# A change to a kernel

A Trainium2 kernel in Tile. Each change is traced through the code before it is run; then its result is given, and at the end why.

## The inputs

From the reference program:

~~~python
D_MODEL = 1024
BATCH = 1
SEQ = 512
DEPTH = 1
D_CONV = 1024
CONV_K = 31
D_RNN = 1280
LRU_HEADS = 16
LRU_BLOCK = D_RNN // LRU_HEADS
LRU_CONV_K = 4
LRU_C = 8.0
D_FF = ((int(math.ceil(8 * D_MODEL / 3)) + 255) // 256) * 256
IN_SPLITS = (2 * D_CONV, D_RNN, D_RNN, D_MODEL, D_MODEL)
D_IN = sum(IN_SPLITS)
EPS = 1e-6
kernel_name = "hybrid_conformer_conv_rglru_gated_block"
_drawn_inputs = setup_inputs
def setup_inputs(seed: int = 0) -> dict:
    key = jax.random.key(seed)
    ks = jax.random.split(key, 32)
    f32 = jnp.float32
    L = DEPTH
    def nrm(k, shape, fan_in, scale=1.0):
        return jax.random.normal(k, shape, f32) * (scale * fan_in ** -0.5)
    def small(k, shape, s=0.02):
        return jax.random.normal(k, shape, f32) * s
    x = jax.random.normal(ks[0], (BATCH, SEQ, D_MODEL), f32)
    a0 = jax.random.uniform(ks[16], (L, D_RNN), f32, 0.9, 0.999)
    lru_lambda = jnp.log(a0) - jnp.log1p(-a0)
    return {
        "x": x,
        "norm1_g": 1.0 + small(ks[1], (L, D_MODEL)),
        "w_in": nrm(ks[2], (L, D_MODEL, D_IN), D_MODEL),
        "b_in": small(ks[3], (L, D_IN)),
        "conv_dw_w": nrm(ks[4], (L, CONV_K, D_CONV), CONV_K),
        "conv_dw_b": small(ks[5], (L, D_CONV)),
        "conv_ln_g": 1.0 + small(ks[6], (L, D_CONV)),
        "conv_ln_b": small(ks[7], (L, D_CONV)),
        "conv_w_out": nrm(ks[8], (L, D_CONV, D_MODEL), D_CONV),
        "conv_b_out": small(ks[9], (L, D_MODEL)),
        "lru_conv_w": nrm(ks[10], (L, LRU_CONV_K, D_RNN), LRU_CONV_K),
        "lru_conv_b": small(ks[11], (L, D_RNN)),
        "lru_wa": nrm(ks[12], (L, LRU_HEADS, LRU_BLOCK, LRU_BLOCK), LRU_BLOCK),
        "lru_ba": small(ks[13], (L, D_RNN)),
        "lru_wx": nrm(ks[14], (L, LRU_HEADS, LRU_BLOCK, LRU_BLOCK), LRU_BLOCK),
        "lru_bx": small(ks[15], (L, D_RNN)),
        "lru_lambda": lru_lambda,
        "lru_w_out": nrm(ks[17], (L, D_RNN, D_MODEL), D_RNN),
        "w_mix_out": nrm(ks[18], (L, D_MODEL, D_MODEL), D_MODEL),
        "norm2_g": 1.0 + small(ks[19], (L, D_MODEL)),
        "ffn_w1": nrm(ks[20], (L, D_MODEL, D_FF), D_MODEL),
        "ffn_w3": nrm(ks[21], (L, D_MODEL, D_FF), D_MODEL),
        "ffn_w2": nrm(ks[22], (L, D_FF, D_MODEL), D_FF),
        "norm_f_g": 1.0 + small(ks[23], (D_MODEL,)),
    }
def setup_inputs(seed=0):
    import zlib
    import numpy as np
    out = dict(_drawn_inputs(seed))
    spreads = {}
    factors = {'norm1_g': 5.179,
     'b_in': 2.971,
     'conv_dw_b': 16.362,
     'conv_ln_g': 40.078,
     'conv_ln_b': 42.212,
     'conv_b_out': 30.379,
     'lru_conv_b': 11.073,
     'lru_ba': 41.321,
     'lru_bx': 35.742,
     'norm2_g': 16.303,
     'norm_f_g': 24.489}
    for name, (base, spread) in spreads.items():
        noise = np.random.default_rng([zlib.crc32(name.encode()), seed]).standard_normal(out[name].shape)
        drawn = base * np.exp(spread * noise) if base else spread * noise
        out[name] = __import__('jax').numpy.asarray(drawn.astype(out[name].dtype))
    for name, factor in factors.items():
        out[name] = (out[name] * factor).astype(out[name].dtype)
    return out
~~~

## The kernel

This version passes the check below.

~~~python
from contextlib import ExitStack
import concourse.bass as bass
import concourse.tile as tile
from concourse import mybir
from concourse.masks import make_identity
from concourse._compat import with_exitstack
F32 = mybir.dt.float32
F32R = mybir.dt.float32r
AF = mybir.ActivationFunctionType
ALU = mybir.AluOpType
P = 128
T = 512
D = 1024
DC = 1024
DR = 1280
DF = 2816
KC = 31
KL = 4
EPS = 1e-6
LRU_C = 8.0
NH, HB = 16, 80
NT = T // P
ND = D // P
NR = DR // P
NF = DF // P
SLOTS, SHORT, GATES = 59, 5, 6
RAW = 6
HL = 5
AHEAD = 4
WARM = 12
FEW, MANY = 32, 112
LAG = 12
PLAIN, FIRST = 0, (1, 2)
EARLY_SUMS, SUMS_AHEAD = 4, 3
SUMS_AT, SUMS_STEP, SUMS_LAG = 4, 3, 2
ROWS = [
    ("norm1_g", 8), ("b_in", 52), ("conv_dw_b", 8), ("conv_ln_g", 8), ("conv_ln_b", 8),
    ("conv_b_out", 8), ("lru_conv_b", 10), ("lru_ba", 10), ("lru_bx", 10),
    ("lru_lambda", 10), ("norm2_g", 8), ("lru_conv_w", 40),
    ("conv_dw_w", 248),
]
def gate_pieces():
    out = []
    for j in range(5):
        lo, hi = P * j, P * (j + 1)
        heads = range(lo // HB, (hi - 1) // HB + 1)
        main, runs, blocks, at = [], [], [], 0
        for h in heads:
            c0, c1 = max(lo, HB * h), min(hi, HB * (h + 1))
            main.append((c0 - lo, c1 - c0, c0 - lo, c1 - c0, h, c0 - HB * h, c0 - HB * h))
            for r0, r1 in ((HB * h, c0), (c1, HB * (h + 1))):
                if r1 > r0:
                    assert r0 // P == (r1 - 1) // P
                    runs.append((at, r1 - r0, r0 // P, r0 % P))
                    blocks.append((at, r1 - r0, c0 - lo, c1 - c0, h, r0 - HB * h, c0 - HB * h))
                    at += r1 - r0
        assert at == (112 if j % 2 else FEW)
        out.append((main, runs, blocks))
    return out
@with_exitstack
def tile_block(ctx, tc, a, out):
    nc = tc.nc
    pool = lambda name, bufs, **k: ctx.enter_context(tc.tile_pool(name=name, bufs=bufs, **k))
    consts = pool("consts", 1)
    raws = pool("raws", RAW)
    hls = pool("hls", HL)
    psum = pool("psum", 6, space=bass.MemoryType.PSUM)
    psum2 = pool("psum2", 2, space=bass.MemoryType.PSUM)
    def tiles(tag, bufs):
        p_ = pool(tag, bufs)
        return lambda name, dtype=F32: p_.tile([P, T], dtype, tag=tag, name=name)
    longt, shortt, gatet = tiles("long", SLOTS), tiles("short", SHORT), tiles("gate", GATES)
    def pairt(name, dtype=F32R):
        return longt(f"{name}h", dtype), longt(f"{name}l", dtype)
    def bank(name):
        return psum.tile([P, T], F32, tag="mm", name=name)
    def bank2(name):
        return psum2.tile([P, T], F32, tag="cv", name=name)
    vec, act, pe, pool_e = nc.vector, nc.scalar, nc.tensor, nc.gpsimd
    newest = {}
    def sub(eng, o, x, y):
        return eng.tensor_tensor(out=o, in0=x, in1=y, op=ALU.subtract)
    def split_to(h, l, full, eng, copy=act.copy):
        copy(h, full)
        last = sub(eng, l, full, h.bitcast(F32))
        if eng is pool_e:
            newest["sub"] = last.ins
        return h, l
    def split(name, full, eng, p_=None, copy=act.copy):
        p_ = p_ or pairt(name)
        return split_to(*p_, full, eng, copy)
    chunks = []
    held = {}
    emitted = [0]
    def wchunk(key, src, kt, cols, where="hl", lo=pool_e, after=None):
        chunks.append((key, src, kt, cols, where, lo, after))
    def emit_chunk():
        key, src, kt, cols, where, lo, after = chunks[emitted[0]]
        emitted[0] += 1
        n = kt * cols
        if where == "made":
            raw = src()
        else:
            raw = raws.tile([P, 1024], F32, tag="raw", name=f"raw_{key}")
        rv = raw[:, :n]
        if where == "made":
            pass
        elif callable(src):
            src(raw)
        else:
            newest["load"] = nc.sync.dma_start(rv.rearrange("p (k n) -> p k n", k=kt), src).ins
        if where != "long":
            hl = hls.tile([P, 2, 1024], F32R, tag="hl", name=f"hl_{key}")
            h, l = split_to(hl[:, 0, :n], hl[:, 1, :n], rv, lo)
            if after:
                after(rv, h)
            held[key] = (h.rearrange("p (k n) -> p k n", k=kt), l.rearrange("p (k n) -> p k n", k=kt))
        else:
            held[key] = [
                split_to(longt(f"{key}h{i}", F32R), longt(f"{key}l{i}", F32R), rv[:, i * T : (i + 1) * T], lo)
                for i in range(2)
            ]
    def emit_to(n):
        while emitted[0] < min(len(chunks), n):
            emit_chunk()
    def weights(key, ahead=AHEAD):
        i = next(i for i, c in enumerate(chunks) if c[0] == key)
        emit_to(i + 1 + ahead)
        return held.pop(key)
    w_in = a["w_in"][0].rearrange("(k p) n -> p k n", p=P)
    def w_in_chunk(m):
        wchunk(f"in{m}", w_in[:, :, m * P : (m + 1) * P], ND, P)
    GLU, RX, RG, GA, GB = 0, 16, 26, 36, 44
    pieces = gate_pieces()
    gate_view = lambda v: v.rearrange("p (g e n) -> p g e n", g=2, e=2)
    def gate_chunk(j):
        main, runs, blocks = pieces[j % 5]
        def load(raw):
            pool_e.memset(raw[:, :512], 0.0)
            v = gate_view(raw[:, :512])
            for gi, name in enumerate(("lru_wa", "lru_wx")):
                for ei, blk in ((0, main), (1, blocks)):
                    for r, nr, c, ncol, h, hr, hc in blk:
                        nc.sync.dma_start(v[r : r + nr, gi, ei, c : c + ncol], a[name][0, h + 8 * (j // 5), hr : hr + nr, hc : hc + ncol])
        def below(rv, h):
            if j % 5 % 2 == 0:
                x, y_ = (gate_view(v)[:, :, 1, :] for v in (rv, h))
                vec.tensor_copy(y_[FEW : 2 * FEW], x[:FEW])
                sub(pool_e, y_[2 * FEW : 3 * FEW], x[:FEW], y_[:FEW].bitcast(F32))
        wchunk(f"gate{j}", load, 1, 512, after=below)
    ORDER = """u0 u1 rx0 rx1 gb0 rx2 u2 g0 rx3 gb1 g1 u3 rx4 g2 gb2 r0 r1 u4 g3 rx5 rg0 g4 rx6 rg1 u5 r2 r3 g5 rx7
        gb3 rg2 rx8 g6 rg3 u6 r4 r5 g7 rx9 gb4 rg4 u7 g8 r6 r7 rg5 gb5 g9 rg6 gb6 r8 r9 rg7 gb7 ga0 rg8 ga1 rg9
        ga2 ga3 ga4 ga5 ga6 ga7""".split()
    ORDER = [(t.rstrip("0123456789"), int(t.lstrip("abcdefghijklmnopqrstuvwxyz"))) for t in ORDER]
    for kind, j in ORDER:
        if kind == "g":
            gate_chunk(j)
        elif kind == "u":
            w_in_chunk(GLU + j)
            w_in_chunk(GLU + 8 + j)
        elif kind != "r":
            w_in_chunk({"rx": RX, "rg": RG, "gb": GB, "ga": GA}[kind] + j)
    lru_out = a["lru_w_out"][0].rearrange("(k p) n -> p k n", p=P)
    for j in range(8):
        for hf in range(2):
            wchunk(f"lo{j}_{hf}", lru_out[:, 5 * hf : 5 * hf + 5, j * P : (j + 1) * P], 5, P, lo=vec)
    conv_out = a["conv_w_out"][0].rearrange("(k p) n -> p k n", p=P)
    for j in [0, 4, 1, 5, 2, 6, 3, 7]:
        wchunk(f"co{j}", conv_out[:, :, j * P : (j + 1) * P], ND, P, lo=vec)
    dram = ctx.enter_context(tc.tile_pool(name="dram", bufs=1, space=bass.MemoryType.DRAM))
    class Quartered:
        def __init__(self, name, w, kh, lo, parts=()):
            self.name, self.w, self.kh = name, w, kh
            self.parts = {n: [None] * kh for n in parts}
            kept = [n for n in ("t2", "t1", "t4", "t3") if n not in parts]
            self.sums = [dram.tile([P, len(kept) * T], F32, tag=f"{name}s_{k}", name=f"{name}s_{k}") for k in range(kh)]
            self.at = {}
            def quarter(n, k):
                if n[0] == "t":
                    return self.sums_at(n, k)
                i, h = int(n[1]) - 1, int(n[2]) - 1
                return w[:, k + kh * i, h * T : (h + 1) * T]
            def chunk(key, of):
                def load(raw_t):
                    for i, q in enumerate(of):
                        nc.sync.dma_start(raw_t[:, i * T : (i + 1) * T], quarter(*q))
                for i, q in enumerate(of):
                    self.at[q] = (f"{name}{key}", i)
                wchunk(f"{name}{key}", load, len(of), T, lo=lo)
            for p_ in (("b11", "t1", "b21"), ("t2", "t3", "b22"), ("t4",)):
                p_ = [n for n in p_ if n not in parts]
                for k in range(kh):
                    if len(p_) % 2 and k % 2 == 0:
                        chunk(f"{p_[-1]}_{k}", [(p_[-1], i) for i in (k, k + 1) if i < kh])
                    if len(p_) > 1:
                        chunk(f"{p_[0]}_{k}", [(n, k) for n in p_[:2]])
        def sums_at(self, n, k, c0=0, c1=T):
            at = T * [n_ for n_ in ("t2", "t1", "t4", "t3") if n_ not in self.parts].index(n)
            return self.sums[k][:, at + c0 : at + c1]
        def order(self):
            return [j for k in range(self.kh) for j in (k, k + self.kh)]
        def get(self, k, *names, ahead=AHEAD):
            out = []
            for n in names:
                if n in self.parts:
                    out.append(self.parts[n][k])
                    continue
                key, i = self.at[n, k]
                if key not in self.loaded:
                    self.loaded[key] = weights(key, ahead)
                h, l = self.loaded[key]
                out.append((h[:, i, :], l[:, i, :]))
            return out
        loaded = {}
        def make_sums(self, k):
            q = [raws.tile([P, 1024], F32, tag="raw", name=f"{self.name}ws{k}_{i}") for i in range(2)]
            for i, v in enumerate(q):
                nc.sync.dma_start(v, self.w[:, k + self.kh * i, :])
            (q11, q12), (q21, q22) = ((v[:, :T], v[:, T:]) for v in q)
            sub(vec, q22, q22, q12)
            sub(vec, q12, q12, q11)
            vec.tensor_tensor(out=q11, in0=q22, in1=q11, op=ALU.add)
            sub(vec, q21, q21, q11)
            for n, v in (("t1", q12), ("t2", q11), ("t3", q22), ("t4", q21)):
                if n in self.parts:
                    self.parts[n][k] = split(f"{self.name}{n}{k}", v, vec)
                else:
                    nc.sync.dma_start(self.sums_at(n, k), v)
    mixq = Quartered("mx", a["w_mix_out"][0].rearrange("(k p) n -> p k n", p=P), ND // 2, vec, ("t1", "t4"))
    w1 = a["ffn_w1"][0].rearrange("(k p) n -> p k n", p=P)
    w3 = a["ffn_w3"][0].rearrange("(k p) n -> p k n", p=P)
    KF = NF // 2
    def f_quarter(n, k, w_, c0, c1):
        c, j = 4 * (int(n[1]) - 1), k + KF * (int(n[2]) - 1)
        return w_[:, c + c0 : c + c1, j * P : (j + 1) * P]
    f_raw = {}
    def f_load(n, k):
        raw = raws.tile([P, 1024], F32, tag="raw", name=f"raw_f{n}_{k}")
        for i, w_ in enumerate((w1, w3)):
            nc.sync.dma_start(raw[:, i * T : (i + 1) * T].rearrange("p (k n) -> p k n", k=4), f_quarter(n, k, w_, 0, 4))
        f_raw[n, k] = raw
        return raw
    def f_sums(k):
        q11, q12, q21, q22 = (f_raw[n, k] for n in ("b11", "b12", "b21", "b22"))
        sub(pool_e, q22, q22, q12)
        sub(pool_e, q12, q12, q11)
        pool_e.tensor_tensor(out=q11, in0=q22, in1=q11, op=ALU.add)
        sub(pool_e, q21, q21, q11)
        for n, v in (("t1", q12), ("t2", q11), ("t3", q22), ("t4", q21)):
            f_raw[n, k] = v
    def f_chunk(n, k):
        def source():
            if n[0] == "t":
                return f_raw[n, k]
            if n == "b22":
                f_load("b12", k)
            return f_load(n, k)
        wchunk(f"f{n}_{k}", source, 8, P, "made", vec, (lambda rv, h: f_sums(k)) if n == "b22" else None)
    def plain_chunks(k):
        for j in (k, k + KF):
            wchunk(f"f1_{j}", w1[:, :, j * P : (j + 1) * P], ND, P, lo=vec)
            wchunk(f"f3_{j}", w3[:, :, j * P : (j + 1) * P], ND, P, lo=vec)
    for k in FIRST:
        f_chunk("b11", k)
        f_chunk("b21", k)
    plain_chunks(PLAIN)
    for k in range(KF):
        if k != PLAIN:
            for n in ("b22", "t2", "t1", "t3", "t4") if k in FIRST else ("b11", "b21", "b22", "t2", "t1", "t3", "t4"):
                f_chunk(n, k)
    outq = Quartered("o", a["ffn_w2"][0].rearrange("(k p) n -> p k n", p=P), NF // 2, vec)
    def make_out_sums():
        todo = [(k, c) for k in range(KF) for c in (0, 256)]
        sums_due = []
        n = 0
        while todo or sums_due:
            if sums_due and n >= sums_due[0][0]:
                sums_due.pop(0)[1]()
            if todo and n >= SUMS_AT and (n - SUMS_AT) % SUMS_STEP == 0:
                k, c = todo.pop(0)
                raw = raws.tile([P, 1024], F32, tag="raw", name=f"ows{k}_{c}")
                with tc.issue_after(newest["load"]):
                    for i in range(2):
                        nc.sync.dma_start(
                            raw[:, 512 * i : 512 * i + 512].rearrange("p (h n) -> p h n", h=2),
                            outq.w[:, k + KF * i, :].rearrange("p (h n) -> p h n", h=2)[:, :, c : c + 256],
                        )
                def sums(raw=raw, k=k, c=c):
                    q11, q12, q21, q22 = (raw[:, 256 * m : 256 * m + 256] for m in range(4))
                    with tc.issue_after(newest["sub"]):
                        sub(pool_e, q22, q22, q12)
                        sub(pool_e, q12, q12, q11)
                        pool_e.tensor_tensor(out=q11, in0=q22, in1=q11, op=ALU.add)
                        sub(pool_e, q21, q21, q11)
                        pool_e.dma_start(
                            outq.sums[k][:, :].rearrange("p (m n) -> p m n", m=4)[:, :, c : c + 256],
                            raw.rearrange("p (m n) -> p m n", m=4),
                        )
                sums_due.append((n + SUMS_LAG, sums))
            n += 1
            yield
    x2_kept = [[dram.tile([P, T], F32, tag=f"x2k{t}{h}", name=f"x2k{t}{h}") for h in range(2)] for t in range(NT)]
    n_rows = sum(n for _, n in ROWS)
    n_first = ROWS[0][1] + ROWS[1][1]
    par = consts.tile([P, n_rows], F32, name="par")
    row_at = lambda c: (0, c) if c < n_first else (1 + (c - n_first) // P, (c - n_first) % P)
    at, col, parts = 0, {}, []
    for name, n in ROWS:
        col[name] = at
        src = a[name]
        src = src.rearrange("l k (c p) -> (l k c) p", p=P) if len(src.shape) == 3 else src.rearrange("l (c p) -> (l c) p", p=P)
        done = 0
        while done < n:
            m = min(n - done, P - row_at(at + done)[1])
            parts.append((at + done, m, src[done : done + m, :]))
            done += m
        at += n
    rowt = [longt(f"rows{b}") for b in range(row_at(n_rows - 1)[0] + 1)]
    def load_rows(i):
        lo, m, src = parts[i]
        b, r = row_at(lo)
        nc.sync.dma_start(rowt[b][r : r + m, :P], src)
    x_nat = a["x"].rearrange("b (t p) d -> p (b t) d", p=P)
    xt = [[longt(f"x{t}{h}") for h in range(2)] for t in range(NT)]
    def load_x(t):
        for h in range(2):
            nc.sync.dma_start(xt[t][h], x_nat[:, t, h * T : (h + 1) * T])
    eps_t = consts.tile([P, 1], F32, name="eps_t")
    vec.memset(eps_t, EPS)
    warm = consts.tile([P, 1], F32, name="warm")
    act.activation(warm, eps_t, AF.Sqrt)
    ident = consts.tile([P, P], F32, name="ident")
    make_identity(nc, ident)
    ones = consts.tile([P, P], F32, name="ones")
    vec.memset(ones, 1.0)
    onesr = consts.tile([P, P], F32R, name="onesr")
    act.copy(onesr, ones)
    wp = bank2("warm")
    for _ in range(WARM):
        pe.matmul(wp[:, :P], ones, ones, start=True, stop=True)
    first = [i for i, (lo, _, _) in enumerate(parts) if lo < n_first]
    load_x(0)
    load_x(1)
    for i in first:
        load_rows(i)
    def rows_turned(c0, c1):
        pt = bank2(f"par_ps{c0}")
        for c in range(c0, c1, P):
            m = min(P, c1 - c)
            pe.transpose(pt[:, c - c0 : c - c0 + m], rowt[row_at(c)[0]][:m, :P], ident[:m, :m])
        vec.tensor_copy(par[:, c0:c1], pt[:, : c1 - c0])
    def pc(name, i):
        return par[:, col[name] + i : col[name] + i + 1]
    def mm3(ps, ws, xs, lo_last=False):
        n = 3 * len(ws)
        i = 0
        three = [((wh, xh), (wh, xl), (wl, xh)) for (wh, wl), (xh, xl) in zip(ws, xs)]
        if lo_last:
            three = [q[:2] for q in three] + [q[2:] for q in three]
        for l, r in (q for qs in three for q in qs):
            pe.matmul(ps, l, r, start=i == 0, stop=i == n - 1)
            i += 1
    def w_tiles(key, kt, ahead=AHEAD):
        h, l = weights(key, ahead)
        return [(h[:, k, :], l[:, k, :]) for k in range(kt)]
    stats = consts.tile([P, 3 * NT, 3], F32, name="stats")
    n_stats = [0]
    def rstd_begin(half, junk):
        i = n_stats[0]
        n_stats[0] += 1
        ss, r = stats[:, i, :2], stats[:, i, 2:3]
        act.activation(junk, half, AF.Square, accum_out=ss[:, 0:1])
        vec.tensor_scalar(out=ss[:, 0:1], in0=ss[:, 0:1], scalar1=1.0 / D, scalar2=EPS, op0=ALU.mult, op1=ALU.add)
        return ss, r
    def rstd_end(begun, half, junk):
        ss, r = begun
        act.activation(junk, half, AF.Square, accum_out=ss[:, 1:2])
        act.activation(r, ss[:, 1:2], AF.Sqrt, scale=1.0 / D, bias=ss[:, 0:1])
        vec.reciprocal(r, r)
        return r
    def rstd_of(halves, junk, between=None):
        begun = rstd_begin(halves[0], junk[0])
        if between:
            between()
        return rstd_end(begun, halves[1], junk[1])
    def turn_half(name, rows, gname, dest, hf, bk, some=range(ND)):
        cs = slice(hf * 256, hf * 256 + 256)
        for c in some:
            ps = bk[c % len(bk)](f"{name}{hf}{c}")
            for t in range(2):
                src = rows[2 * hf + t][c // 4][:, (c % 4) * P : (c % 4 + 1) * P]
                pe.transpose(ps[:, t * P : (t + 1) * P], src, ident)
            g = pc(gname, c)
            h, l = (v[:, cs] for v in dest[c])
            act.activation(h, ps[:, :256], AF.Copy, scale=g)
            last = vec.scalar_tensor_tensor(out=l, in0=ps[:, :256], scalar=g, in1=h.bitcast(F32), op0=ALU.mult, op1=ALU.subtract)
        return last.ins
    def parts_of(pair_tiles, cs=slice(0, T)):
        return [(h[:, cs], l[:, cs]) for h, l in pair_tiles]
    h1p = [pairt(f"h1{c}") for c in range(ND)]
    def norm1_rows(t):
        junk = [shortt(f"n1j{t}{h}") for h in range(2)]
        r = rstd_of(xt[t], junk)
        for h in range(2):
            vec.tensor_scalar(out=xt[t][h], in0=xt[t][h], scalar1=r, scalar2=None, op0=ALU.mult)
    HALVES = [slice(0, 256), slice(256, 512)]
    EARLY = 2
    EARLY_IN = [(GLU + j + 8 * o) for j in range(EARLY) for o in range(2)]
    early = []
    def early_mm(i, hf):
        m = EARLY_IN[i]
        if hf == 0:
            early.append((m, w_tiles(f"in{m}", ND, 0), bank(f"z{m}")))
        _, ws, ps = early[i]
        mm3(ps[:, HALVES[hf]], ws, parts_of(h1p, HALVES[hf]), lo_last=hf == 0)
    ET = mybir.EngineType
    with tc.manual_schedule(engines={ET.PE, ET.Activation, ET.DVE, ET.SP}):
        norm1_rows(0)
        norm1_rows(1)
        rows_turned(0, n_first)
        emit_to(1)
        turn_half("tx", xt, "norm1_g", h1p, 0, [bank, bank, bank, bank2])
        emit_to(2)
        load_x(2)
        load_x(3)
        norm1_rows(2)
        norm1_rows(3)
        emit_to(3)
        for i in range(len(parts)):
            if i not in first:
                load_rows(i)
        early_mm(0, 0)
        early_mm(1, 0)
        turn_half("tx", xt, "norm1_g", h1p, 1, [bank2, bank, bank])
        emit_to(4)
        early_mm(2, 0)
        early_mm(3, 0)
        rows_turned(n_first, n_rows)
        for i in range(4):
            early_mm(i, 1)
    h1 = parts_of(h1p)
    lam = par[:, col["lru_lambda"] : col["lru_lambda"] + NR]
    sm = consts.tile([P, 6, NR], F32, name="sm")
    ab, e, s, s2, po, c4 = (sm[:, i, :] for i in range(6))
    vec.tensor_scalar(out=e, in0=lam, scalar1=-1.0, scalar2=None, op0=ALU.mult)
    vec.tensor_tensor(out=ab, in0=lam, in1=e, op=ALU.max)
    vec.tensor_scalar(out=c4, in0=e, scalar1=0.0, scalar2=None, op0=ALU.max)
    act.activation(e, ab, AF.Exp, scale=-1.0)
    vec.tensor_scalar(out=s, in0=e, scalar1=2.0, scalar2=None, op0=ALU.add)
    vec.reciprocal(s, s)
    vec.tensor_tensor(out=s, in0=s, in1=e, op=ALU.mult)
    vec.tensor_tensor(out=s2, in0=s, in1=s, op=ALU.mult)
    n_terms = 9
    vec.tensor_scalar(out=po, in0=s2, scalar1=1.0 / (2 * n_terms - 1), scalar2=1.0 / (2 * n_terms - 3), op0=ALU.mult, op1=ALU.add)
    for k in range(n_terms - 3, -1, -1):
        vec.tensor_tensor(out=po, in0=po, in1=s2, op=ALU.mult)
        vec.tensor_scalar(out=po, in0=po, scalar1=1.0 / (2 * k + 1), scalar2=None, op0=ALU.add)
    vec.tensor_tensor(out=po, in0=po, in1=s, op=ALU.mult)
    vec.scalar_tensor_tensor(out=c4, in0=po, scalar=2.0, in1=c4, op0=ALU.mult, op1=ALU.add)
    c8 = consts.tile([P, NR], F32, name="c8")
    vec.tensor_scalar(out=c8, in0=c4, scalar1=-LRU_C / 2, scalar2=None, op0=ALU.mult)
    vec.tensor_scalar(out=c4, in0=c4, scalar1=-LRU_C / 4, scalar2=None, op0=ALU.mult)
    bh = consts.tile([P, 2, NR], F32, name="bh")
    for g, name in enumerate(("lru_ba", "lru_bx")):
        vec.tensor_scalar(out=bh[:, g, :], in0=par[:, col[name] : col[name] + NR], scalar1=0.5, scalar2=None, op0=ALU.mult)
    def b_in(m):
        return pc("b_in", m)
    ready = {m: ps for m, _, ps in early}
    def in_mm(m):
        if m in ready:
            return ready.pop(m)
        ws = w_tiles(f"in{m}", ND)
        ps = bank(f"z{m}")
        mm3(ps, ws, h1)
        return ps
    u = []
    un = []
    def dw(c, s):
        return pc("conv_dw_w", (KC - 1 - s) * 8 + c)
    def beside():
        tot = None
        for c0 in range(0, 8, 2):
            while len(u) < c0 + 2:
                yield
            cs = (c0, c0 + 1)
            acc = {}
            for c in cs:
                acc[c] = bank2(f"cv{c}")
                act.activation(acc[c], u[c], AF.Identity, scale=dw(c, 0), bias=pc("conv_dw_b", c))
            for s in range(1, KC):
                for c in cs:
                    vec.scalar_tensor_tensor(out=acc[c][:, s:], in0=u[c][:, : T - s], scalar=dw(c, s), in1=acc[c][:, s:], op0=ALU.mult, op1=ALU.add)
                    yield
            for c in cs:
                act.copy(u[c], acc[c])
                yield
        uc = u
        def column_mean(name, tot, scale):
            ps = bank2(f"{name}p")
            for i, v in enumerate(tot):
                pe.matmul(ps, onesr, v, start=i == 0, stop=i == 1)
            act.activation(ps, ps, AF.Copy, scale=scale)
            return ps
        def pause(n):
            for _ in range(n):
                yield
        tot = longt("lnmt")
        vec.tensor_tensor(out=tot, in0=uc[0], in1=uc[1], op=ALU.add)
        for c in range(2, 8):
            yield
            vec.tensor_tensor(out=tot, in0=tot, in1=uc[c], op=ALU.add)
        tot = split("lnms", tot, vec)
        yield from pause(LAG)
        mean = column_mean("lnm", tot, 1.0 / DC)
        yield
        tot = longt("lnvt")
        for c in range(8):
            sub(vec, uc[c], uc[c], mean)
            q = tot if c == 0 else shortt(f"sq{c}")
            act.activation(q, uc[c], AF.Square)
            yield
            if c:
                vec.tensor_tensor(out=tot, in0=tot, in1=q, op=ALU.add)
                yield
        tot = split("lnvs", tot, vec)
        yield from pause(LAG)
        rs = column_mean("lnv", tot, 1.0 / DC)
        act.activation(rs, rs, AF.Sqrt, bias=eps_t)
        vec.reciprocal(rs, rs)
        yield from pause(5)
        for c in range(8):
            vec.tensor_tensor(out=uc[c], in0=uc[c], in1=rs, op=ALU.mult)
            yield
            act.activation(uc[c], uc[c], AF.Silu, scale=pc("conv_ln_g", c), bias=pc("conv_ln_b", c))
            un.append(split(f"un{c}", uc[c], vec))
            yield
    side = beside()
    def run_beside(n):
        for _ in range(n):
            next(side, None)
    def glu(j):
        pv = in_mm(GLU + j)
        run_beside(6 if j > 1 else 0)
        pg = in_mm(GLU + 8 + j)
        sg = shortt(f"sg{j}")
        act.activation(sg, pg, AF.Sigmoid, bias=b_in(GLU + 8 + j))
        uj = longt(f"u{j}")
        vec.scalar_tensor_tensor(out=uj, in0=pv, scalar=b_in(GLU + j), in1=sg, op0=ALU.add, op1=ALU.mult)
        u.append(uj)
        run_beside(6 if j else 0)
    xb, xbp = [], []
    def rx(j):
        ps = in_mm(RX + j)
        act.activation(ps, ps, AF.Identity, bias=b_in(RX + j))
        o = longt(f"xb{j}")
        lw = lambda s: pc("lru_conv_w", (KL - 1 - s) * NR + j)
        act.activation(o, ps, AF.Identity, scale=lw(0), bias=pc("lru_conv_b", j))
        for s in range(1, KL):
            vec.scalar_tensor_tensor(out=o[:, s:], in0=ps[:, : T - s], scalar=lw(s), in1=o[:, s:], op0=ALU.mult, op1=ALU.add)
        xb.append(o)
        p_ = pairt(f"xb{j}")
        split(f"xb{j}", o, vec, p_)
        xbp.append(p_)
        ext_in(j)
    ext = {}
    def ext_in(i):
        g5, i5 = i - i % 5, i % 5
        for j5 in range(5):
            for at_, nr, tl, r0 in pieces[j5][1]:
                if tl != i5:
                    continue
                key = g5 + j5
                if key not in ext:
                    ext[key] = pairt(f"ext{key}") if j5 % 2 else (longt(f"ext{key}", F32R),)
                src = [v[r0 : r0 + nr, :].bitcast(F32) for v in xbp[i]]
                places = [(0, at_, 0), (1, at_, 1)] if j5 % 2 else [(0, at_ + FEW * k, k % 2) for k in range(3)]
                for d, at0, k in places:
                    nc.sync.dma_start(ext[key][d][at0 : at0 + nr, :].bitcast(F32), src[k])
    hs = xb
    def gates(j):
        hv, lv = (gate_view(v[:, 0, :]) for v in weights(f"gate{j}"))
        j5 = j % 5
        banks = []
        for g in range(2):
            ps = bank(f"g{j}_{g}")
            (wh, oh), (wl, ol) = ((v[:, g, 0, :], v[:, g, 1, :]) for v in (hv, lv))
            xh, xl = xbp[j]
            mms = [(wh, xh), (wh, xl), (wl, xh)]
            if j5 % 2:
                eh, el = ext[j]
                mms += [(l[:MANY], r[:MANY]) for l, r in ((oh, eh), (oh, el), (ol, eh))]
            else:
                mms.append((oh[: 3 * FEW], ext[j][0][: 3 * FEW]))
            for k, (l, r) in enumerate(mms):
                pe.matmul(ps, l, r, start=k == 0, stop=k == len(mms) - 1)
            banks.append(ps)
        r_, i_ = banks
        th = gatet(f"th{j}")
        act.activation(th, r_, AF.Tanh, scale=0.5, bias=bh[:, 0, j : j + 1])
        act.activation(i_, i_, AF.Tanh, scale=0.5, bias=bh[:, 1, j : j + 1])
        A = gatet(f"ea{j}")
        act.activation(A, th, AF.Exp, scale=c8[:, j : j + 1], bias=c8[:, j : j + 1])
        act.activation(r_, th, AF.Tanh, scale=c4[:, j : j + 1], bias=c4[:, j : j + 1])
        vec.scalar_tensor_tensor(out=r_, in0=A, scalar=1.0, in1=r_, op0=ALU.add, op1=ALU.mult)
        vec.scalar_tensor_tensor(out=xb[j], in0=i_, scalar=1.0, in1=xb[j], op0=ALU.add, op1=ALU.mult)
        vec.tensor_scalar(out=A, in0=r_, scalar1=1.0, scalar2=None, op0=ALU.add)
        vec.scalar_tensor_tensor(out=th, in0=A, scalar=1.0, in1=r_, op0=ALU.add, op1=ALU.mult)
        rec[j] = A, th
    rec = {}
    def recur(j):
        A, m2 = rec.pop(j)
        mu = bank(f"mu{j}")
        act.activation(mu, m2, AF.Sqrt, scale=-0.25)
        vec.tensor_tensor(out=mu, in0=xb[j], in1=mu, op=ALU.mult)
        vec.tensor_tensor_scan(xb[j], A, mu, 0.0, op0=ALU.mult, op1=ALU.add)
    sgb, sga = [None] * 8, [None] * 8
    def sig(base, j, dest, name):
        ps = in_mm(base + j)
        dest[j] = longt(f"{name}{j}")
        act.activation(dest[j], ps, AF.Sigmoid, bias=b_in(base + j))
    y = []
    def rg(j):
        ps = in_mm(RG + j)
        act.activation(ps, ps, AF.Gelu_apprx_tanh, bias=b_in(RG + j))
        vec.tensor_tensor(out=ps, in0=hs[j], in1=ps, op=ALU.mult)
        y.append(split(f"y{j}", ps, vec))
    sums_steps = make_out_sums()
    for kind, j in ORDER:
        next(sums_steps, None)
        if kind == "u":
            glu(j)
        elif kind == "rx":
            rx(j)
            run_beside(4)
        elif kind == "g":
            gates(j)
        elif kind == "r":
            recur(j)
        elif kind == "rg":
            rg(j)
            run_beside(6)
        elif kind == "gb":
            sig(GB, j, sgb, "sgb")
            run_beside(6)
        else:
            sig(GA, j, sga, "sga")
            run_beside(8)
    for j in range(8):
        ws = w_tiles(f"lo{j}_0", 5) + w_tiles(f"lo{j}_1", 5)
        ps = bank(f"yb{j}")
        mm3(ps, ws, y)
        vec.tensor_tensor(out=sgb[j], in0=ps, in1=sgb[j], op=ALU.mult)
        run_beside(8)
        next(sums_steps, None)
        if j in (2, 4, 6):
            mixq.make_sums(j // 2 - 1)
    yb = sgb
    run_beside(1000)
    for _ in sums_steps:
        pass
    add = lambda o, x, y: vec.tensor_tensor(out=o, in0=x, in1=y, op=ALU.add)
    LO, HI = HALVES
    class Sevenfold:
        def __init__(self, q):
            self.q, self.uv, self.ops = q, {}, {}
            self.name, self.kh = q.name, q.kh
        def tile(self, j, make):
            k, i = j % self.kh, j // self.kh
            if i == 0:
                self.uv[k] = longt(f"{self.name}u{k}"), longt(f"{self.name}v{k}")
            for dst, cs in zip(self.uv[k], HALVES):
                make(cs, dst[:, HALVES[i]])
            if i and self.name != "o":
                self.pair(k)
        def pair(self, k):
            n = self.name
            if k in self.ops:
                return
            ua, va = self.uv[k]
            u_ = split(f"{n}us{k}", ua, vec)
            s1 = shortt(f"{n}s1{k}")[:, LO]
            add(s1, va[:, LO], va[:, HI])
            sp = longt(f"{n}s1p{k}", F32R)
            split_to(sp[:, LO], sp[:, HI], s1, vec)
            e = (gatet if n == "o" and k < GATES else longt)(f"{n}e{k}")
            sub(vec, e[:, HI], ua[:, LO], va[:, LO])
            sub(vec, va[:, LO], s1, ua[:, LO])
            sub(vec, e[:, LO], ua[:, HI], va[:, LO])
            self.ops[k] = u_, sp, e, va
        def product(self, banks, i, x_, w_, start, stop, again=False):
            (xh, xl), (wh, wl) = x_, w_
            ts = slice(i * P, (i + 1) * P)
            for n, (l_, r_) in enumerate(((xh, wh), (xh, wl), (xl, wh))):
                pe.matmul(banks[i], l_[:, ts], r_, start=start and n == 0, stop=stop and n == 2, skip_group_check=again)
        def run(self, sums, begun, end):
            n, kh, get = self.name, self.kh, self.q.get
            quarter = lambda p_, cs: tuple(v[:, cs] for v in p_)
            plus = lambda t, h, b_: add(sums[t][h], b_, sums[t][h])
            late = []
            r1, r2, r5 = ([bank(f"{n}{r}{i}") for i in range(2)] for r in ("r1", "r2", "r5"))
            for k in range(kh):
                for kk in range(min(kh, k + 1 + SUMS_AHEAD)):
                    self.pair(kk)
                wb21, wb11, wt1 = get(k, "b21", "b11", "t1")
                u_, sp, e, va = self.ops[k]
                todo = [(r1, quarter(u_, LO), wb11), (r2, quarter(u_, HI), wb21), (r5, (sp[:, LO], sp[:, HI]), wt1)]
                ends = k == kh - 1
                order = [(r, i) for i in range(2) for r in (0, 1)] + [(2, 0), (2, 1)] if ends else [(r, i) for r in range(3) for i in range(2)]
                for r, i in order:
                    self.product(todo[r][0], i, *todo[r][1:], k == 0, ends)
                    if ends and r == 1:
                        plus(i, 0, r1[i])
                        plus(i, 0, r2[i])
                late.append((split(f"{n}eb{k}", e, vec), split(f"{n}vb{k}", va, vec)))
                if k == 0:
                    begun()
            r2, r7 = [bank(f"{n}r3{i}") for i in range(2)], [bank2(f"{n}r7{i}") for i in range(2)]
            def second(k, wb22, wt2, wt3):
                e, va = late[k]
                todo = [(r7, quarter(e, HI), wt3), (r1, quarter(va, LO), wt2), (r2, quarter(e, LO), wb22)]
                ends = k == kh - 1
                order = [(r, i) for i in range(2) for r in (1, 2)] + [(0, 0), (0, 1)] if ends else [(r, i) for r in range(3) for i in range(2)]
                for r, i in order:
                    self.product(todo[r][0], i, *todo[r][1:], r != 1 and k == 0, ends, r == 1)
            def third(i, ks):
                for k in ks:
                    self.product(r1, i, quarter(late[k][1], HI), *get(k, "t4"), False, k == kh - 1, True)
            for k in range(kh - 1):
                second(k, *get(k, "b22", "t2", "t3"))
                if k == 0:
                    for i in range(2):
                        plus(i, 1, r5[i])
                        plus(2 + i, 1, r5[i])
            act.activation(warm, late[-1][1][0][:, :1].bitcast(F32), AF.Sqrt, scale=0.0, bias=eps_t)
            last = get(kh - 1, "b22", "t2", "t3", ahead=AHEAD - 1)
            end(lambda: second(kh - 1, *last), plus, r1, r2, r7, third)
    m7 = Sevenfold(mixq)
    for n, j in enumerate(mixq.order()):
        ws = w_tiles(f"co{j}", ND)
        ps = bank(f"ya{j}")
        mm3(ps, ws, un)
        o = sga[j]
        vec.scalar_tensor_tensor(out=o, in0=ps, scalar=pc("conv_b_out", j), in1=o, op0=ALU.add, op1=ALU.mult)
        m7.tile(j, lambda cs, dst: add(dst, o[:, cs], yb[j][:, cs]))
        if n == 0:
            mixq.make_sums(3)
    x2 = [[longt(f"x2{t}{h}") for h in range(2)] for t in range(NT)]
    for t in range(NT):
        for h in range(2):
            nc.sync.dma_start(x2[t][h], x_nat[:, t, h * T : (h + 1) * T])
    h2p = [pairt(f"h2{c}") for c in range(ND)]
    xs = []
    def mix_end(second, plus, r1, r2, r7, third):
        sc = [[longt(f"xs{t}{h}") for h in range(2)] for t in range(NT)]
        xs.extend(sc)
        begun = [rstd_begin(x2[t][0], sc[t][0]) for t in range(2)]
        def scaled(t, h):
            r = rstd_end(begun[t], x2[t][h], sc[t][h])
            for i in range(2):
                vec.tensor_scalar(out=sc[t][i], in0=x2[t][i], scalar1=r, scalar2=None, op0=ALU.mult)
                nc.sync.dma_start(x2_kept[t][i][:, :], x2[t][i])
        with tc.manual_schedule(engines={ET.PE, ET.Activation, ET.DVE}):
            second()
            plus(0, 1, r1[0])
            plus(0, 1, r2[0])
            plus(2, 1, r1[0])
            plus(1, 1, r1[1])
            plus(1, 1, r2[1])
            plus(3, 1, r1[1])
            for t in range(2):
                scaled(t, 1)
            for i in range(2):
                third(i, range(2))
            for q in range(2):
                turn_half("th", xs, "norm2_g", h2p, 0, [bank], range(4 * q, 4 * q + 4))
                for i in range(2):
                    third(i, [2 + q])
            for i in range(2):
                plus(2 + i, 1, r7[i])
                plus(2 + i, 0, r7[i])
            begun.extend(rstd_begin(x2[t][1], sc[t][1]) for t in (2, 3))
            emit_to(emitted[0] + 1)
            for i in range(2):
                plus(2 + i, 0, r1[i])
            for t in (2, 3):
                scaled(t, 0)
    m7.run(x2, lambda: None, mix_end)
    o7 = Sevenfold(outq)
    def ffn_out(j, p1, p3):
        s_ = shortt(f"si{j}")
        act.activation(s_, p1, AF.Silu)
        o7.tile(j, lambda cs, dst: vec.tensor_tensor(out=dst, in0=s_[:, cs], in1=p3[:, cs], op=ALU.mult))
    def f_product(ps, k, x_, w_, again=False, ahead=AHEAD):
        h, l = weights(f"f{w_}_{k}", ahead)
        for i in range(2):
            for c, (xh, xl) in enumerate(x_):
                for m, (lw, rx_) in enumerate(((h, xh), (h, xl), (l, xh))):
                    pe.matmul(
                        ps[:, HALVES[i]], lw[:, 4 * i + c, :], rx_, start=not (again or i or c or m),
                        stop=bool(i and c == 3 and m == 2), skip_group_check=True,
                    )
    first = {}
    for k in FIRST:
        first[k] = bank(f"fr1_{k}"), bank(f"fr2_{k}")
        for i, (ps, w_) in enumerate(zip(first[k], ("b11", "b21"))):
            f_product(ps, k, parts_of(h2p[4 * i : 4 * i + 4], HALVES[0]), w_, ahead=0)
    turned = turn_half("th", xs, "norm2_g", h2p, 1, [bank2])
    h2 = parts_of(h2p)
    with tc.issue_after(turned):
        emit_to(emitted[0] + 3)
    f_in = {n: [] for n in ("a11", "a12", "a22", "s1", "s2", "s3", "s4")}
    def f_inputs():
        for k in range(4):
            a1, a2 = [longt(f"hf{c}") for c in (k, k + 4)]
            for v, c in ((a1, k), (a2, k + 4)):
                pool_e.tensor_tensor(out=v, in0=h2p[c][0].bitcast(F32), in1=h2p[c][1].bitcast(F32), op=ALU.add)
            g = [longt(f"hs{k}_{i}") for i in range(2)]
            s1, s2, s3, s4 = (v[:, cs] for v in g for cs in HALVES)
            add(s1, a1[:, HI], a2[:, HI])
            sub(vec, s2, s1, a1[:, LO])
            sub(vec, s3, a1[:, LO], a1[:, HI])
            sub(vec, s4, a2[:, LO], s2)
            s12, s34 = [split(f"hs{k}_{i}", v, vec) for i, v in enumerate(g)]
            for n, p_, cs in (
                ("a11", h2p[k], LO), ("a12", h2p[k + 4], LO), ("a22", h2p[k + 4], HI),
                ("s1", s12, LO), ("s2", s12, HI), ("s3", s34, LO), ("s4", s34, HI),
            ):
                f_in[n].append(tuple(v[:, cs] for v in p_))
    with tc.issue_after(turned):
        f_inputs()
    def begun(k, r1, r2):
        c11 = shortt(f"c11_{k}")
        act.copy(c11, r1)
        add(c11, r2, c11)
        u_, v_ = o7.uv[k] = longt(f"ou{k}"), longt(f"ov{k}")
        f_out(c11, u_[:, LO])
    def f_out(c, dst):
        act.activation(c[:, LO], c[:, LO], AF.Silu)
        vec.tensor_tensor(out=dst, in0=c[:, LO], in1=c[:, HI], op=ALU.mult)
    for k in FIRST:
        begun(k, *first[k])
    for j in (PLAIN, PLAIN + KF):
        p1, p3 = bank(f"f1_{j}"), bank(f"f3_{j}")
        mm3(p1, w_tiles(f"f1_{j}", ND), h2)
        mm3(p3, w_tiles(f"f3_{j}", ND), h2)
        ffn_out(j, p1, p3)
    def ffn_seven(k):
        def product(ps, x_, w_, again=False):
            f_product(ps, k, f_in[x_], w_, again)
        if k in FIRST:
            r1 = first[k][0]
        else:
            r1, r2 = bank(f"fr1_{k}"), bank2(f"fr2_{k}")
            product(r1, "a11", "b11")
            product(r2, "a12", "b21")
            begun(k, r1, r2)
        u_, v_ = o7.uv[k]
        r3, r5, r7 = bank(f"fr3_{k}"), bank2(f"fr5_{k}"), bank(f"fr7_{k}")
        product(r3, "s4", "b22")
        product(r1, "s2", "t2", True)
        q = shortt(f"q_{k}")
        act.copy(q, r1)
        product(r5, "s1", "t1")
        add(q, r5, q)
        c12 = shortt(f"c12_{k}")
        add(c12, r3, q)
        f_out(c12, u_[:, HI])
        product(r7, "s3", "t3")
        c21 = shortt(f"c21_{k}")
        act.copy(c21, r7)
        add(q, r7, q)
        f_out(q, v_[:, HI])
        product(r1, "a22", "t4", True)
        add(c21, r1, c21)
        f_out(c21, v_[:, LO])
    for k in range(KF):
        if k != PLAIN:
            ffn_seven(k)
        if k < EARLY_SUMS:
            o7.pair(k)
    x2 = [[longt(f"x2b{t}{h}") for h in range(2)] for t in range(NT)]
    gf = pairt("gf", F32)
    o_nat = out.rearrange("b (t p) d -> p (b t) d", p=P)
    def loads():
        for t in range(NT):
            for h in range(2):
                nc.sync.dma_start(x2[t][h], x2_kept[t][h][:, :])
        for h in range(2):
            nc.sync.dma_start(gf[h], a["norm_f_g"][h * T : (h + 1) * T].partition_broadcast(P))
    def finish(t, rest=None):
        h = 1 if rest else 0
        o = [shortt(f"of{t}{i}") for i in range(2)]
        def scaled(i):
            vec.tensor_tensor(out=o[i], in0=x2[t][i], in1=gf[i], op=ALU.mult)
        def between():
            scaled(h)
            if rest:
                rest()
            scaled(1 - h)
        r = rstd_of([x2[t][h], x2[t][1 - h]], [bank(f"jk{t}{i}") for i in range(2)], between)
        vec.tensor_scalar(out=o[1 - h], in0=o[1 - h], scalar1=r, scalar2=None, op0=ALU.mult)
        if t == 2:
            vec.tensor_scalar(out=o[h], in0=o[h], scalar1=r, scalar2=None, op0=ALU.mult)
        else:
            act.activation(o[h], o[h], AF.Copy, scale=r)
        for i in (1 - h, h):
            nc.sync.dma_start(o_nat[:, t, i * T : (i + 1) * T], o[i])
    def out_end(second, plus, r1, r2, r7, third):
        kh, hold = outq.kh, 3
        second()
        for i in range(2):
            plus(i, 1, r1[i])
            plus(i, 1, r2[i])
            plus(2 + i, 1, r1[i])
        for i in range(2):
            finish(i)
        for i in range(2):
            for h in (1, 0):
                plus(2 + i, h, r7[i])
        for k in range(kh - hold):
            for i in range(2):
                third(i, [k])
        for k in range(kh - hold, kh):
            outq.get(k, "t4")
        for i in range(2):
            def rest():
                third(i, range(kh - hold, kh))
                plus(2 + i, 0, r1[i])
            finish(2 + i, rest)
    o7.run(x2, loads, out_end)
_INS = [
    "x", "norm1_g", "w_in", "b_in", "conv_dw_w", "conv_dw_b", "conv_ln_g", "conv_ln_b",
    "conv_w_out", "conv_b_out", "lru_conv_w", "lru_conv_b", "lru_wa", "lru_ba", "lru_wx",
    "lru_bx", "lru_lambda", "lru_w_out", "w_mix_out", "norm2_g", "ffn_w1", "ffn_w3", "ffn_w2",
    "norm_f_g",
]
_OUTS = [((1, T, D), "float32")]
def kernel(**inputs):
    import numpy as _np
    import concourse.bacc as _bacc
    import concourse.tile as _tile
    from concourse import mybir as _mybir
    from concourse.bass_utils import run_bass_kernel_spmd as _run
    nc = _bacc.Bacc("TRN2", target_bir_lowering=False, num_devices=1)
    arrays, args = {}, {}
    for name in _INS:
        arr = _np.ascontiguousarray(inputs[name])
        arrays[f"in_{name}_dram"] = arr
        args[name] = nc.dram_tensor(f"in_{name}_dram", arr.shape, _mybir.dt.from_np(arr.dtype), kind="ExternalInput").ap()
    outs = [
        nc.dram_tensor(f"out_{i}_dram", shape, _mybir.dt.from_np(_np.dtype(dtype)), kind="ExternalOutput").ap()
        for i, (shape, dtype) in enumerate(_OUTS)
    ]
    with _tile.TileContext(nc) as tc:
        tile_block(tc, args, outs[0])
    r = _run(nc, [arrays], core_ids=[0])
    return r.results[0]["out_0_dram"]
~~~

## The check

Each version is built for the chip and then run in the instruction-level simulator with its race detector on. The run must end, and the outputs must be finite and agree with the reference within bounds. A version can fail by a data race, a semaphore race, a deadlock, NaN or inf, wrong values, a read of memory that it has not written, or a refusal by the build. The simulator fills memory that was never written with NaN and refuses most reads of bytes that still belong to an earlier tile. Tile gives a tile its slot at its first write; tiles of one tag take their slots in the order in which the code first writes them, while other ready work may be reordered; a deadlock over slots is found when the kernel is built. The race detector takes semaphore waits and drains, with what follows from them, as order. Queue order serves between TensorE's matmuls and transposes, except in the row-tile case below; on another engine it does not order a compute instruction's write after an earlier compute instruction's read, whatever the distance. It also counts as data races, when nothing orders them, two engines on one PSUM bank and 32-partition quadrant, reads included; two matmuls from different row tiles of one tiling mode into one bank and quadrant; and two Pool instructions in which different Q7 cores both read or both write the same 16 partitions, the cores being counted from each operand's start partition. A wait on an engine's compute instruction covers its earlier compute instructions. Most reads of SBUF or PSUM bytes last written under another tensor's name are refused, padding included.

## Change 1, to the kernel above

~~~diff
--- before.py
+++ after.py
@@ -24,7 +24,7 @@
 NR = DR // P
 NF = DF // P
 SLOTS, SHORT, GATES = 59, 5, 6
-RAW = 6
+RAW = 4
 HL = 5
 AHEAD = 4
 WARM = 12
@@ -64,6 +64,7 @@
     consts = pool("consts", 1)
     raws = pool("raws", RAW)
     hls = pool("hls", HL)
+    wsums = pool("wsums", 2)
     psum = pool("psum", 6, space=bass.MemoryType.PSUM)
     psum2 = pool("psum2", 2, space=bass.MemoryType.PSUM)
     def tiles(tag, bufs):
@@ -132,16 +133,22 @@
         wchunk(f"in{m}", w_in[:, :, m * P : (m + 1) * P], ND, P)
     GLU, RX, RG, GA, GB = 0, 16, 26, 36, 44
     pieces = gate_pieces()
+    dram = ctx.enter_context(tc.tile_pool(name="dram", bufs=1, space=bass.MemoryType.DRAM))
+    both = dram.tile([DR, 2 * HB], F32, tag="both", name="both")
+    gate_rows = both.rearrange("r (g n) -> r g n", g=2)
+    def load_gates():
+        for gi, name in enumerate(("lru_wa", "lru_wx")):
+            nc.sync.dma_start(gate_rows[:, gi, :], a[name][0].rearrange("h r n -> (h r) n"))
     gate_view = lambda v: v.rearrange("p (g e n) -> p g e n", g=2, e=2)
     def gate_chunk(j):
         main, runs, blocks = pieces[j % 5]
         def load(raw):
             pool_e.memset(raw[:, :512], 0.0)
             v = gate_view(raw[:, :512])
-            for gi, name in enumerate(("lru_wa", "lru_wx")):
-                for ei, blk in ((0, main), (1, blocks)):
-                    for r, nr, c, ncol, h, hr, hc in blk:
-                        nc.sync.dma_start(v[r : r + nr, gi, ei, c : c + ncol], a[name][0, h + 8 * (j // 5), hr : hr + nr, hc : hc + ncol])
+            for ei, blk in ((0, main), (1, blocks)):
+                for r, nr, c, ncol, h, hr, hc in blk:
+                    at_ = HB * (h + 8 * (j // 5)) + hr
+                    nc.sync.dma_start(v[r : r + nr, :, ei, c : c + ncol], gate_rows[at_ : at_ + nr, :, hc : hc + ncol])
         def below(rv, h):
             if j % 5 % 2 == 0:
                 x, y_ = (gate_view(v)[:, :, 1, :] for v in (rv, h))
@@ -167,7 +174,6 @@
     conv_out = a["conv_w_out"][0].rearrange("(k p) n -> p k n", p=P)
     for j in [0, 4, 1, 5, 2, 6, 3, 7]:
         wchunk(f"co{j}", conv_out[:, :, j * P : (j + 1) * P], ND, P, lo=vec)
-    dram = ctx.enter_context(tc.tile_pool(name="dram", bufs=1, space=bass.MemoryType.DRAM))
     class Quartered:
         def __init__(self, name, w, kh, lo, parts=()):
             self.name, self.w, self.kh = name, w, kh
@@ -235,7 +241,8 @@
         return w_[:, c + c0 : c + c1, j * P : (j + 1) * P]
     f_raw = {}
     def f_load(n, k):
-        raw = raws.tile([P, 1024], F32, tag="raw", name=f"raw_f{n}_{k}")
+        p_, tag = (wsums, "wsum") if n in ("b12", "b22") else (raws, "raw")
+        raw = p_.tile([P, 1024], F32, tag=tag, name=f"raw_f{n}_{k}")
         for i, w_ in enumerate((w1, w3)):
             nc.sync.dma_start(raw[:, i * T : (i + 1) * T].rearrange("p (k n) -> p k n", k=4), f_quarter(n, k, w_, 0, 4))
         f_raw[n, k] = raw
@@ -252,9 +259,11 @@
         def source():
             if n[0] == "t":
                 return f_raw[n, k]
+            raw = f_load(n, k)
             if n == "b22":
-                f_load("b12", k)
-            return f_load(n, k)
+                for m in ("b12", "b11", "b21") if k in FIRST else ("b12",):
+                    f_load(m, k)
+            return raw
         wchunk(f"f{n}_{k}", source, 8, P, "made", vec, (lambda rv, h: f_sums(k)) if n == "b22" else None)
     def plain_chunks(k):
         for j in (k, k + KF):
@@ -278,7 +287,7 @@
                 sums_due.pop(0)[1]()
             if todo and n >= SUMS_AT and (n - SUMS_AT) % SUMS_STEP == 0:
                 k, c = todo.pop(0)
-                raw = raws.tile([P, 1024], F32, tag="raw", name=f"ows{k}_{c}")
+                raw = wsums.tile([P, 1024], F32, tag="wsum", name=f"ows{k}_{c}")
                 with tc.issue_after(newest["load"]):
                     for i in range(2):
                         nc.sync.dma_start(
@@ -429,6 +438,7 @@
         for i in range(len(parts)):
             if i not in first:
                 load_rows(i)
+        load_gates()
         early_mm(0, 0)
         early_mm(1, 0)
         turn_half("tx", xt, "norm1_g", h1p, 1, [bank2, bank, bank])
~~~

### Trace

1. The hunks, in order.
 - `RAW = 4`: pool `raws`, tag "raw", 6 slots become 4.
 - `wsums = pool("wsums", 2)`: a new SBUF pool.
 - `dram` pool moved up; a new DRAM tile `both` [1280, 160], the view `gate_rows` [1280, 2, 80], and `load_gates` with two DMAs.
 - `gate_chunk.load`: one DMA per block now carries both gates out of `gate_rows`.
 - The old `dram` line is removed.
 - `f_load`: b12 and b22 use tag "wsum"; the others keep "raw".
 - `f_chunk.source`: b22 loads first, then b12, and for k in (1, 2) b11 and b21 once more.
 - `make_out_sums`: the `ows` tiles use tag "wsum".
 - `load_gates()` is called inside the first manual schedule.

2. Space. Each slot is [P, 1024] fp32, 4096 bytes per partition. Before: 6 × 4096 = 24576. After: 4 × 4096 + 2 × 4096 = 24576. SBUF does not grow. `both` is 1280 × 160 × 4 = 819200 bytes of DRAM.

3. Shapes of `load_gates`. `a[name][0]` is [16, 80, 80]; "(h r) n" gives [1280, 80]. The target `gate_rows[:, gi, :]` is [1280, 80] with row step 160. gi 0 and 1 together write all 160 columns. These are DRAM-to-DRAM copies on SP without a cast; 1280 runs over 16 engines are 80 each, far below the 65,535 limit that the Trainium skill's "DMA: Bandwidth & Descriptors" sets. They pass.

4. Gate block reads. `v[r : r + nr, :, ei, c : c + ncol]` has shape [nr, 2, ncol]; the source `gate_rows[at_ : at_ + nr, :, hc : hc + ncol]` has the same. The partition is dim 0 only, and later dims step inside the row by 256 elements.
 - j=0, main, h=0: c0=0, c1=80, hr=0, at_=0, rows 0..79. Before: `a[name][0, 0, 0:80, 0:80]`. Equal.
 - j=0, h=1: c0=80, c1=128, at_=80, nr=48, columns 0:48. Its blocks: r0=128..160, hr=48, at_=128, nr=32. Before: head 1, rows 48..80. Equal.
 - j=6 (j%5=1, lo=128), h=1: c0=128, c1=160, hr=48, at_=80·9+48=768. Before: head 9, rows 48..80. Equal.
 - j=9, h=7: lo=512, c0=560, hr=0, at_=80·15=1200, nr=80, ending at 1280, in bounds.

5. Are `both`'s bytes written before the first read, in traced order as well? Gate chunks are read only when `emit_chunk` reaches them. Chunks 0..3 are in0, in8, in1, in9; `g0` stands after rx0, rx1, gb0, rx2, u2. In the manual block `emit_to(4)` is the highest emission, and `early_mm` passes ahead 0. So `load_gates()` is traced before every gate read, and Tile records read-after-write on the `both` tile. The skill page on DMA says one queue does not order two DMAs; the completion wait that Tile makes does, and both sides go through the same tile.

6. Does `load_gates` block SP in the manual order? Its DMAs read inputs and write a fresh DRAM tile, so they wait for no data and for no slot. The load for chunk 3 follows; it is the fourth "raw" tile, so a slot is free even with 4.

7. The memset of `raw[:, :512]` on Pool precedes the block DMAs on the same tile, and the write-after-write is tracked. Bytes outside the blocks are zero. `below` reads x[:FEW], which the e=1 blocks and the memset covered. Unchanged.

8. Can RAW=4 deadlock? A cycle made by the raw slots alone needs a raw tile whose last reader is traced after the first write of the fourth tile behind it. For ordinary chunks `emit_chunk` traces the load and both split instructions together, so the last reader comes before the next tile. `make_sums` takes 2 raw tiles and traces their subtractions, splits and stores before it returns. Closed for these.

9. The f chunks for k ≥ 3: b11_k and b21_k take 2 raw slots; b22_k and b12_k take both wsum slots. `f_sums` makes t2 in b11's tile, t1 in b12's, t3 in b22's and t4 in b21's. t2, t1, t3 and t4 are emitted before b11_{k+1}, so at most 2 raw tiles are open. b22_{k+1} waits for t3_k and t1_k splits, traced earlier; those wait for hl slots that matmuls of chunks before them free. `ffn_seven` consumes b22, t2, t1, t3, t4 in chunk order. No cycle at k=3, at k=6 or at k=10.

10. The chunks for k = 1, 2. First pass: b11_1, b21_1, b11_2, b21_2 each load a raw tile. Would they stay held while the plain chunks want slots? In the old code `f_sums` read them later, which meant 4 held of 6. Now b22_k calls `f_load("b11", k)` and `f_load("b21", k)`, which set `f_raw[n, k] = raw` again before `after` runs `f_sums(k)`. The first tiles' last readers are their own splits, so they are free for `f1_0`, `f3_0`, `f1_11`, `f3_11`. Without the reload, 4 slots would have been stuck; the reload closes that.

11. Are values right there? `raw = f_load(n, k)` returns b22's tile; the split reads it first; then `sub(pool_e, q22, q22, q12)` runs on it, ordered by Tile's write-after-read. All four quarters are fresh loads of the same inputs. For k=2, the wsum pair waits for t3_1 and t1_1, emitted before it.

12. The name `raw_fb11_1` is now made twice. Does the build object? In the passing code `consts.tile(..., name="warm")` and `bank2("warm")` share a name across pools, which does not prove the case inside one pool. Default names come from the variable in loops, so repeats of a name in one pool are ordinary use. Each tile is fully written (two halves of 512) before it is read, so a name clash would not expose unwritten bytes either.

13. Emission around `mix_end`. The mx chunks number 4 + 6 = 10. `get(3, ..., ahead=3)` emits b11_1, b21_1, b11_2; the `emit_to(emitted[0] + 1)` inside emits b21_2. Its raw slot is that of t2_3, four back, whose split is traced before. The hl tiles of t2_3 and b22_2 are last read in `second()`, traced before this emission, so b21_2 joins b11_1, b21_1 and b11_2: 4 of HL = 5. It holds.

14. `ows` tiles. Loads happen at n = 4, 7, 10, ..., 67 (22 of them), sums at n+2. One is open at a time, and two slots suffice. The load at n=10 reuses the slot of n=4, freed by the Pool DMA traced at n=6. The `issue_after(newest["load"])` and `newest["sub"]` edges point to earlier instructions only. `for _ in sums_steps` drains all before any f chunk is emitted, so wsum users do not interleave. `sums` reads 4 × 256 columns, which the two DMAs fill whole.

15. `newest["load"]` is set only in `emit_chunk`'s plain branch; `load_gates` does not touch it. PSUM, semaphores and matmuls are unchanged.

16. Weighing. No fault was found. The riskiest new access is the gate block read from `gate_rows`, closed by `load_gates()` being traced before the chunk of `g0`; next is the 4-slot ring, closed by the reload in `source`. What remains is how the builder treats the 1280-row DRAM tile and the repeated name. The forecast is a pass.

Verdict before the run: it passes the check (chance of passing: 87 in 100).

### Result

The version passed the check.

## Why change 1 passed

A near version deadlocked:

~~~text
DeadlockException: Deadlock detected!
Tile raw_fb12_3_5015 (needed by I-5016, InstDMACopy from kernel.py::247) is waiting for a slot of tag 'wsum' of pool 'wsums' (bufs=2); all of that tag's slots are held by raw_fb12_1_4599, raw_fb12_2_4772.
Tile raw_f1_0_4491 (needed by I-4492, InstDMACopy from kernel.py::112) is waiting for a slot of tag 'raw' of pool 'raws' (bufs=4); all of that tag's slots are held by raw_fb11_1_4149, raw_fb11_2_4179, raw_fb21_1_4173, raw_fb21_2_4328.
If the tiles on a line above must be live at the same time, raise bufs= for their tag or give some of them another tag.
  line 962, in kernel: with _tile.TileContext(nc) as tc:
~~~

From that version to this one:

~~~diff
--- before.py
+++ after.py
@@ -242,5 +242,5 @@
     f_raw = {}
     def f_load(n, k):
-        p_, tag = (wsums, "wsum") if n == "b12" else (raws, "raw")
+        p_, tag = (wsums, "wsum") if n in ("b12", "b22") else (raws, "raw")
         raw = p_.tile([P, 1024], F32, tag=tag, name=f"raw_f{n}_{k}")
         for i, w_ in enumerate((w1, w3)):
@@ -260,7 +260,9 @@
             if n[0] == "t":
                 return f_raw[n, k]
+            raw = f_load(n, k)
             if n == "b22":
-                f_load("b12", k)
-            return f_load(n, k)
+                for m in ("b12", "b11", "b21") if k in FIRST else ("b12",):
+                    f_load(m, k)
+            return raw
         wchunk(f"f{n}_{k}", source, 8, P, "made", vec, (lambda rv, h: f_sums(k)) if n == "b22" else None)
     def plain_chunks(k):
~~~

The tightest place is the ring of 4 "raw" slots. For k in `FIRST`, `b11` and `b21` are loaded before `plain_chunks(PLAIN)`, so four raw tiles exist when `f1_0` wants one.

The near version kept them. Its `source` loaded only `f_load("b12", k)` and `b22`, so `f_sums(k)`, traced after the plain chunks, still read the early `b11` and `b21` tiles through `f_raw`. Its message names exactly those holders: `raw_fb11_1`, `raw_fb11_2`, `raw_fb21_1`, `raw_fb21_2`, with `raw_f1_0` waiting. First writes of one tag follow code order, so none could be freed. The "wsum" wait of `raw_fb12_3` behind `raw_fb12_1` and `raw_fb12_2` is likely a consequence.

Here `for m in ("b12", "b11", "b21") if k in FIRST else ("b12",):` loads both quarters again and replaces the `f_raw` entries before `f_sums(k)`. The early tiles end at their own splits, so `f1_0` gets a slot. Each set of sums then holds two raw tiles and two "wsum" tiles. RAW = 6 had left two slots free beside the four held.

The rule is the message's slot accounting with the code-order rule of the check. The gate reads are also sound: `load_gates()` writes all of `both` before any gate chunk is emitted.

On a chip. No chip run of this version is shown, and a pass in the simulator leaves that open.

The trace in hindsight. Step 10 decided it: it found the four early tiles, said that without the reload they would be stuck, and the near version's message names those four.

Step 13 is false in "`get(3, ..., ahead=3)` emits b11_1, b21_1, b11_2". Of the ten mx chunks, `t2_2` has index 8, so `get(2, ...)` with ahead 4 already reached 8 + 1 + 4 = 13 chunks, those three included. `get(3, ...)` reaches 9 + 1 + 3 = 13 and emits nothing. The slot finding for `b21_2` stands.

Step 12 rested on a guess about the builder; the pass settles that repeated tile names inside one pool are accepted. It also settles, for the check, the 1280-row DRAM tile.

To carry over. When a pool's slots are cut, list the tiles loaded early but read again by later-traced code, and check that they leave enough slots for those tiles of that tag first written in between that must be live at the same time; a reload frees them only if it replaces the handle before the late reader is traced.
